# A change to a kernel

A Trainium2 kernel in Tile. Each change is traced through the code before it is run; then its result is given, and at the end why.

## The inputs

From the reference program:

~~~python
D_MODEL = 1024
BATCH = 1
SEQ = 1024
DEPTH = 2
N_MEM = 256
X_HEADS = 4
X_HEAD_DIM = 128
X_WIDTH = X_HEADS * X_HEAD_DIM
MLA_HEADS = 12
QK_NOPE = 128
QK_ROPE = 64
V_HEAD = 128
Q_LORA = 384
KV_LORA = 256
ROPE_THETA = 10000.0
MIX_WIDTH = MLA_HEADS * V_HEAD
INNER = MIX_WIDTH + X_WIDTH
RWKV_HEAD = 64
RWKV_HEADS = MIX_WIDTH // RWKV_HEAD
DECAY_LORA = 64
ICLR_LORA = 64
GN_EPS = 64e-5
NORM_EPS = 1e-6
Q_BLOCK = 128
N_MIXERS = 2
N_MLA = (DEPTH + 1) // 2
N_RWKV = DEPTH // 2
MLA_IN = Q_LORA + KV_LORA + QK_ROPE + X_WIDTH + INNER
RWKV_SHIFT = 3 * MIX_WIDTH + DECAY_LORA + ICLR_LORA
RWKV_IN = RWKV_SHIFT + X_WIDTH + INNER
kernel_name = 'hybrid_mla_rwkv7_memxattn_gated'
_first_inputs = setup_inputs
_narrow_inputs = setup_inputs
~~~

The reference program's inputs, by name, type and shape:

~~~text
x: float32 [1, 1024, 1024]
mem: float32 [1, 256, 1024]
positions: int32 [1, 1024]
norm_g: float32 [2, 1024]
mem_norm_g: float32 [2, 1024]
w_mem_kv: float32 [2, 1024, 1024]
w_in_mla: float32 [1, 1024, 3264]
mla_q_norm_g: float32 [1, 384]
mla_kv_norm_g: float32 [1, 256]
mla_w_uq: float32 [1, 384, 2304]
mla_w_ukv: float32 [1, 256, 3072]
w_in_rwkv: float32 [1, 1024, 7296]
rwkv_mu: float32 [1, 4736]
rwkv_w0: float32 [1, 1536]
rwkv_w2: float32 [1, 64, 1536]
rwkv_a0: float32 [1, 1536]
rwkv_a2: float32 [1, 64, 1536]
rwkv_k_k: float32 [1, 1536]
rwkv_k_a: float32 [1, 1536]
rwkv_r_k: float32 [1, 1536]
rwkv_gn_w: float32 [1, 1536]
rwkv_gn_b: float32 [1, 1536]
w_out: float32 [2, 2048, 1024]
final_g: float32 [1024]
~~~

## The kernel

This version passes the check below. Parts that the changes do not touch are left out, as marked.

~~~python
from contextlib import ExitStack
import numpy as np
import concourse.bass as bass
from concourse import mybir
F32 = mybir.dt.float32
F32R = mybir.dt.float32r
BF16 = mybir.dt.bfloat16
I32 = mybir.dt.int32
AF = mybir.ActivationFunctionType
ALU = mybir.AluOpType
AX = mybir.AxisListType
PSUM = bass.MemoryType.PSUM
DRAM = bass.MemoryType.DRAM
P = 128
T = 512
S = 1024
D = 1024
NH = 12
C0 = float(np.exp(-0.5))
S0 = (8, 8, 6)
B0 = 10
MH = (13, 14, 15, 16)
EG = 1
F0 = ((20, 4), (21, 4), (22, 4), (23, 8), (24, 13))
F1 = ((25, 12), (26, 16))
ATT_SCALE = float(192.0 ** -0.5)
MEM_SCALE = float(128.0 ** -0.5)
NEG = -1.0e30
TWO_PI = 6.283185307179586
HALF_PI = 1.5707963267948966
RC1 = 6.28125
RC2 = float(np.float32(round((TWO_PI - RC1) * 2.0**21) / 2.0**21))
RC3 = float(np.float32(TWO_PI - RC1 - RC2))
CCOL, CONES, CI, CB, CAM, CU = 0, 8, 136, 264, 392, 648
NCST = CU + 256
PNG, PMG, PFG, PQG, PKVG, PMU, PW0 = 0, 16, 32, 40, 43, 45, 82
PA0, PKK, PKA, PRK, PGW, PGB = PW0 + 12, PW0 + 24, PW0 + 36, PW0 + 48, PW0 + 60, PW0 + 72
NPRM = PW0 + 84
def interleave(*gens):
    live = [[0, n, g] for g, n in gens]
    while live:
        it = min(live, key=lambda x: (x[0] + 1) / x[1])
        it[0] += 1
        if next(it[2], "end") == "end":
            live.remove(it)
class Build:
    def __init__(self, tc, A, st):
        self.tc, self.nc, self.A = tc, tc.nc, A
        self.n = 0
        pool = lambda name, bufs, **kw: st.enter_context(tc.tile_pool(name=name, bufs=bufs, **kw))
        self.const = pool("const", 1)
        self.wp = pool("w", 4)
        self.w2p = pool("w2", 1)
        self.ws = pool("ws", 4)
        self.smp = pool("sm", 4)
        self.heap = pool("heap", 54)
        self.heap2 = pool("heap2", 12)
        self.mmp = pool("mmp", 2, space=PSUM)
        self.dram = pool("dram", 1, space=DRAM)
        self.ysp = [None, None]
        dt = lambda s: self.dram.tile([P, T], F32, tag=s, name=s)
        self.mkd = [[dt(f"mk{l}{i}") for i in range(2)] for l in range(2)]
        self.mvd = [[dt(f"mv{l}{i}") for i in range(2)] for l in range(2)]
        self.carry = [self.dram.tile([P, P], F32, tag=f"cr{p}", name=f"cr{p}") for p in range(NH)]
        self.setup()
    def name(self, s):
        self.n += 1
        return f"{s}_{self.n}"
    def g(self, shape=(P, T), dt=F32, s="g"):
        return self.heap.tile(list(shape), dt, tag="g", name=self.name(s))
    def e(self, s, dt=F32):
        return self.heap2.tile([P, T], dt, tag="e", name=self.name(s))
    def c(self, shape, dt, s):
        return self.const.tile(list(shape), dt, tag=s, name=s)
    def setup(self):
        nc, A = self.nc, self.A
        self.cst = self.c([P, NCST], F32, "cst")
        self.prm = self.c([P, NPRM], F32, "prm")
        nc.sync.dma_start(self.prm[:], A["prm"])
        nc.sync.dma_start(self.cst[:, :CI], A["cst"][:, :CI])
        self.ident = self.cst[:, CI : CI + P]
        self.ones = self.cst[:, CONES : CONES + P]
        self.bones = self.cst[:, CB : CB + P]
        self.col = lambda i: self.cst[:, CCOL + i : CCOL + i + 1]
        self.eps_n = self.col(1)
        self.eps_g = self.col(2)
        self.omu = self.c([P, 37], F32, "omu")
        nc.vector.tensor_scalar(self.omu[:], self.prm[:, PMU : PMU + 37], -1.0, 1.0, ALU.mult, ALU.add)
        self.oka = self.c([P, 12], F32, "oka")
        nc.vector.tensor_scalar(self.oka[:], self.prm[:, PKA : PKA + 12], -1.0, 1.0, ALU.mult, ALU.add)
    def pc(self, i):
        return self.prm[:, i : i + 1]
    def split(self, hi, lo, src):
        self.nc.scalar.copy(hi, src)
        self.nc.vector.tensor_sub(lo, src, hi.bitcast(F32))
    def split_scaled(self, src, scale, s):
        hi, lo = self.g(dt=F32R, s=s + "h"), self.g(dt=F32R, s=s + "l")
        self.nc.scalar.activation(hi[:], src, AF.Copy, scale=scale)
        self.nc.vector.scalar_tensor_tensor(lo[:], src, scale, hi[:].bitcast(F32), ALU.mult, ALU.subtract)
        return hi, lo
    def split_g(self, src, s):
        hi, lo = self.g(dt=F32R, s=s + "h"), self.g(dt=F32R, s=s + "l")
        self.split(hi[:], lo[:], src)
        return hi, lo
    def weights(self, src, cols=1024):
        nc = self.nc
        res = []
        for c in range(0, cols, T):
            n = min(T, cols - c)
            raw = self.wp.tile([P, T], F32, tag="wr", name=self.name("wr"))
            hi = self.ws.tile([P, T], F32R, tag="wh", name=self.name("wh"))
            lo = self.ws.tile([P, T], F32R, tag="wl", name=self.name("wl"))
            nc.sync.dma_start(raw[:, :n], src[:, c : c + n])
            nc.scalar.copy(hi[:, :n], raw[:, :n])
            nc.gpsimd.tensor_sub(lo[:, :n], raw[:, :n], hi[:, :n].bitcast(F32))
            res.append((hi, lo))
        return res
    def mm3(self, ps, a, b, start, stop):
        mm = self.nc.tensor.matmul
        mm(ps, a[0], b[0], start=start, stop=False)
        mm(ps, a[0], b[1], start=False, stop=False)
        mm(ps, a[1], b[0], start=False, stop=stop)
    def mmt(self):
        return self.mmp.tile([P, T], F32, tag="mm", name=self.name("mm"))
    def gemm(self, ps, w, x, K, cw=128):
        per = T // cw
        for k in range(K):
            hi, lo = w[k // per]
            o = (k % per) * cw
            self.mm3(ps, (hi[:, o : o + cw], lo[:, o : o + cw]), x[k], k == 0, k == K - 1)
    def squares(self, acc, x, N=T):
        nc = self.nc
        if acc is None:
            acc = self.g(s="sqa")
            nc.scalar.activation(acc[:, :N], x, AF.Square)
        else:
            sq = self.g(s="sqb")
            nc.scalar.activation(sq[:, :N], x, AF.Square)
            nc.vector.tensor_add(acc[:, :N], acc[:, :N], sq[:, :N])
        return acc
    def rstd(self, acc, width, aux, N=T):
        nc = self.nc
        ps = aux()
        nc.tensor.matmul(ps[:, :N], self.ones, acc[:, :N], start=True, stop=True)
        std = self.g(s="std")
        nc.scalar.activation(std[:, :N], ps[:, :N], AF.Sqrt, bias=self.eps_n, scale=1.0 / width)
        r = self.g(s="rstd")
        nc.vector.reciprocal(r[:, :N], std[:, :N])
        return r
    def normed(self, x, gcol, r, N=T):
        t = self.g(s="nrm")
        self.nc.vector.scalar_tensor_tensor(t[:, :N], x, self.pc(gcol), r[:, :N], ALU.mult, ALU.mult)
        return t
    def mem_norm(self, l, aux):
        nc, A = self.nc, self.A
        raw = []
        for i in range(4):
            t = self.g(s="memr")
            nc.sync.dma_start(t[:], A["memT"][:, i * T : (i + 1) * T])
            raw.append(t)
        half = lambda k: raw[k // 2][:, (k % 2) * 256 : (k % 2) * 256 + 256]
        acc = None
        for k in range(8):
            acc = self.squares(acc, half(k), 256)
        r = self.rstd(acc, D, aux, 256)
        ms = []
        for i in range(4):
            t = self.g(s="mn")
            for j in range(2):
                k = 2 * i + j
                nc.vector.scalar_tensor_tensor(
                    t[:, j * 256 : j * 256 + 256], half(k), self.pc(PMG + l * 8 + k), r[:, :256], ALU.mult, ALU.mult
                )
            hi, lo = self.split_g(t[:], "m")
            for j in range(2):
                ms.append((hi[:, j * 256 : j * 256 + 256], lo[:, j * 256 : j * 256 + 256]))
        return ms
    def mem_kv(self, l, ms):
        nc, A = self.nc, self.A
        mk, mv = [], []
        for h in range(4):
            if h % 2 == 0:
                mk.append(self.g([P, 2, 256], s="mk"))
            w = self.weights(A["wmk"][l, h])
            ps = self.mmt()
            self.gemm(ps[:, :256], w, ms, 8)
            nc.scalar.copy(mk[-1][:, h % 2, :], ps[:, :256])
        for cb in range(2):
            ws = self.weights(A["wmv"][l, cb, 0]) + self.weights(A["wmv"][l, cb, 1])
            ps = self.mmt()
            for mb in range(2):
                for k in range(8):
                    hi, lo = ws[k // 2]
                    o = (k % 2) * 256
                    m = tuple(x[:, mb * P : mb * P + P] for x in ms[k])
                    self.mm3(
                        ps[:, mb * 256 : mb * 256 + 256], m, (hi[:, o : o + 256], lo[:, o : o + 256]), k == 0, k == 7
                    )
            t = self.g(s="mv")
            nc.scalar.copy(t[:], ps[:])
            mv.append(t)
        for i, t in enumerate(mk):
            nc.sync.dma_start(self.mkd[l][i][:].rearrange("p (h m) -> p h m", h=2), t[:])
        for i, t in enumerate(mv):
            nc.sync.dma_start(self.mvd[l][i][:], t[:])
    def softmax(self, segs, out=None):
        nc = self.nc
        sm = self.smp.tile([P, 8], F32, tag="sm", name=self.name("sm"))
        n = len(segs)
        for i, (ps, own, _) in enumerate(segs):
            nc.vector.tensor_reduce(sm[:, i : i + 1], ps[:, :own], AX.X, ALU.max, negate=True)
        if n > 1:
            nc.vector.tensor_tensor(out=sm[:, 0:1], in0=sm[:, 0:1], in1=sm[:, 1:2], op=ALU.min)
        out = out or [self.g(s="p") for _ in segs]
        for i, (p, (ps, own, full)) in enumerate(zip(out, segs)):
            nc.scalar.activation(p[:, :own], ps[:, :own], AF.Exp, bias=sm[:, 0:1], accum_out=sm[:, 2 + i : 3 + i])
            if own < full:
                nc.gpsimd.memset(p[:, own:full], 0.0)
        if n > 1:
            nc.vector.tensor_tensor(out=sm[:, 2:3], in0=sm[:, 2:3], in1=sm[:, 3:4], op=ALU.add)
        nc.vector.reciprocal(sm[:, 4:5], sm[:, 2:3])
        for p, (ps, own, _) in zip(out, segs):
            nc.vector.tensor_scalar_mul(p[:, :own], p[:, :own], sm[:, 4:5])
        return out
    def mem_attn(self, l, h, q, s_tile, pt_tile, o_tile):
        nc = self.nc
        raw = self.g(s="mkr")
        nc.sync.dma_start(raw[:, :256], self.mkd[l][h // 2][:, h % 2 * 256 : h % 2 * 256 + 256])
        src = self.mvd[l][h // 2][:].rearrange("p (b c) -> p b c", b=2)[:, :, h % 2 * P : h % 2 * P + P]
        nc.sync.dma_start(raw[:, 256:].rearrange("p (b c) -> p b c", b=2), src)
        k = self.g(dt=F32R, s="mks")
        self.split(k[:, :256], k[:, 256:], raw[:, :256])
        k = (k[:, :256], k[:, 256:])
        v = self.g([P, 2, 2, P], F32R, s="mvs")
        self.split(v[:, 0], v[:, 1], raw[:, 256:].rearrange("p (b c) -> p b c", b=2))
        pr = []
        for j in range(4):
            ps = s_tile()
            self.mm3(ps[:, :256], (q[0][:, j * P : j * P + P], q[1][:, j * P : j * P + P]), k, True, True)
            if j % 2 == 0:
                p = self.g(s="mp")
            pr.append(p[:, j % 2 * 256 : j % 2 * 256 + 256])
            self.softmax([(ps, 256, 256)], [pr[j]])
        ps_o = o_tile()
        for mb in range(2):
            pt = pt_tile()
            for j in range(4):
                nc.tensor.transpose(pt[:, j * P : j * P + P], pr[j][:, mb * P : mb * P + P], self.ident)
            hl = self.split_g(pt[:], "mpt")
            self.mm3(ps_o[:], (v[:, 0, mb, :], v[:, 1, mb, :]), (hl[0][:], hl[1][:]), mb == 0, mb == 1)
        return ps_o
    def out_proj(self, l, hf, xin, fin, ring, tile, groups=((12, 16), (0, 4), (4, 8), (8, 12)), direct=None):
        nc, A = self.nc, self.A
        xs, acc = [], None
        for k0, k1 in groups:
            raw, ys = [], []
            for k in range(k0, k1):
                t = direct(k) if direct else None
                if t is None:
                    t = self.g(s="yr")
                    nc.sync.dma_start(t[:], self.ysp[l][k][hf][:])
                raw.append(t)
            for t in raw:
                hi, lo = ring(s="yh", dt=F32R), ring(s="yl", dt=F32R)
                self.split(hi[:], lo[:], t[:])
                ys.append((hi[:], lo[:]))
            c, n = k0 % 4 * P, (k1 - k0) * P
            for m in range(8):
                if k0 == groups[0][0]:
                    xs.append(self.g(s="xr"))
                    nc.sync.dma_start(xs[m][:], xin(m, hf))
                if n == T and m % 2 == 0:
                    ws = self.weights(A["wo"][l, k0 // 4, m // 2])
                elif n < T:
                    o = m % 2 * T + c
                    ws = self.weights(A["wo"][l, k0 // 4, m // 2][:, o : o + n], n) * 2
                ps = tile()
                self.gemm(ps[:], ws[m % 2 : m % 2 + 1], ys, k1 - k0)
                nc.vector.tensor_add(xs[m][:], ps[:], xs[m][:])
                if k0 == groups[-1][0]:
                    acc = self.squares(acc, xs[m][:])
                    fin(m, xs[m], acc)
                yield
    def norm_split(self, xs, acc, gcol, aux, second=0):
        nc = self.nc
        r = self.rstd(acc, D, aux)
        for k, x in enumerate(xs):
            nc.vector.scalar_tensor_tensor(x[:], x[:], self.pc(gcol + k), r[:], ALU.mult, ALU.mult)
            hi, lo = ((self.e if k < second else self.g)(s=s, dt=F32R) for s in ("xnh", "xnl"))
            self.split(hi[:], lo[:], x[:])
            yield hi[:], lo[:]
    def layer0(self):
        nc, A, tc = self.nc, self.A, self.tc
        with ExitStack() as st:
            pool = lambda name, bufs, **kw: st.enter_context(tc.tile_pool(name=name, bufs=bufs, **kw))
            lp = pool("l0", 1)
            psb = pool("l0b", 3, space=PSUM)
            pst = pool("l0t", 2, space=PSUM)
            pso = pool("l0o", 1, space=PSUM)
            b_tile = lambda: psb.tile([P, T], F32, tag="b", name=self.name("b"))
            t_tile = lambda: pst.tile([P, T], F32, tag="pt", name=self.name("pt"))
            o_tile = lambda: pso.tile([P, T], F32, tag="po", name=self.name("po"))
            tl = lambda shape, dt, s: lp.tile(list(shape), dt, tag=s, name=s)
            xn, rx = [], []
            def load_x(hf):
                raws = [self.g(s="x") for _ in range(8)]
                for k, t in enumerate(raws):
                    nc.sync.dma_start(t[:], A["xT"][k * P : k * P + P, hf * T : hf * T + T])
                yield
                acc, xs = None, []
                xn.append(xs)
                for k, t in enumerate(raws):
                    hi, lo, g = self.g(dt=F32R, s="xh"), self.g(dt=F32R, s="xl"), self.pc(PNG + k)
                    nc.scalar.activation(hi[:], t[:], AF.Copy, scale=g)
                    nc.vector.scalar_tensor_tensor(lo[:], t[:], g, hi[:].bitcast(F32), ALU.mult, ALU.subtract)
                    acc = self.squares(acc, t[:])
                    xs.append((hi[:], lo[:]))
                    if k == 7:
                        rx.append(self.rstd(acc, D, b_tile))
                    yield
            def proj(i, hfs=(0, 1)):
                w = self.weights(A["wu0"][i])
                res = []
                for hf in hfs:
                    ps = self.mmt()
                    self.gemm(ps[:], w, xn[hf], 8)
                    t = self.e("u")
                    nc.vector.tensor_mul(t[:], ps[:], rx[hf][:])
                    res.append(t)
                return res
            raw = [[None] * 6 for _ in range(2)]
            def low(hf):
                for i in range(6):
                    w = self.weights(A["wu0"][i])
                    ps = self.mmt()
                    self.gemm(ps[:], w, xn[hf], 8)
                    t = raw[hf][i] = self.e("c")
                    nc.scalar.copy(t[:], ps[:])
                    nc.vector.tensor_mul(t[:], t[:], rx[hf][:])
                    yield
            def lora(i0, n, gcol, hf, alloc):
                acc = None
                for t in raw[hf][i0 : i0 + n]:
                    acc = self.squares(acc, t[:])
                r = self.rstd(acc, n * P, b_tile)
                res = []
                for i, t in enumerate(raw[hf][i0 : i0 + n]):
                    nc.vector.scalar_tensor_tensor(t[:], t[:], self.pc(gcol + i), r[:], ALU.mult, ALU.mult)
                    hi, lo = (alloc(f"c{x}{i0 + i}{hf}") for x in "hl")
                    self.split(hi[:], lo[:], t[:])
                    res.append((hi[:], lo[:]))
                return res
            cos, sin = tl([P, S], F32, "cos"), tl([P, S], F32, "sin")
            def tables(hf):
                pi = self.heap.tile([P, T], I32, tag="g", name=self.name("pos"))
# ... lines 356 to 360 left out
                ni = self.heap.tile([P, T], I32, tag="g", name=self.name("ni"))
# ... lines 362 to 374 left out
            def rope(q, hf):
                sl = slice(hf * T, hf * T + T)
                sw, t = self.g(s="rs"), self.g(s="rt")
                for b in range(4):
                    nc.sync.dma_start(sw[32 * b : 32 * b + 32, :], q[32 * (b ^ 1) : 32 * (b ^ 1) + 32, :])
                nc.vector.tensor_mul(t[:], q[:], cos[:, sl])
                nc.gpsimd.tensor_mul(sw[:], sw[:], sin[:, sl])
                nc.vector.tensor_add(t[:], t[:], sw[:])
                return t
            idb, msk = tl([P, P], BF16, "idb"), tl([P, P], BF16, "msk")
            self.ysp[0] = [[self.dram.tile([P, T], F32, tag=f"y0_{k}_{hf}", name=f"y0_{k}_{hf}") for hf in range(2)] for k in range(16)]
            gsp = [[self.dram.tile([P, T], F32, tag=f"g0_{k}_{hf}", name=f"g0_{k}_{hf}") for hf in range(2)] for k in range(16)]
            cq, ckv, kr = [], [], []
            def lows(hf):
                cq.append(lora(0, 3, PQG, hf, lambda s: tl([P, T], F32R, s)))
                yield
                ckv.append(lora(3, 2, PKVG, hf, lambda s: self.g(dt=F32R, s=s)))
                yield
                kr.append(self.split_g(rope(raw[hf][5], hf)[:], "kr"))
                yield
            for _ in load_x(0):
                pass
            later = load_x(1)
            next(later)
# ... lines 399 to 406 left out
            )
            interleave((later, 8), (steps, 4))
            def gate(m):
                res = proj(10 + m)
                for t in res:
                    nc.scalar.activation(t[:], t[:], AF.Silu)
                return res
# ... lines 414 to 426 left out
            def gates():
                for m in range(12):
                    for hf, t in enumerate(gate(m)):
                        nc.sync.dma_start(gsp[m][hf][:], t[:])
                    yield
            tables(0)
            steps = low(1)
            interleave((steps, 3), (lows(0), 3))
            ms, early = [], gates()
            def memory():
                ms.extend(self.mem_norm(0, b_tile))
                yield
                tables(1)
                yield
            interleave((steps, 3), (memory(), 2))
            for _ in range(2):
                next(early)
            self.mem_kv(0, ms)
            interleave((mem_heads(), 16), (early, 10), (lows(1), 9))
            heads = [dict() for _ in range(NH)]
            def project(h):
                hp, hd = h // 2, heads[h]
                rot = []
                if h % 2 == 0:
                    w = self.weights(A["wuq"][12 + hp], 384)
                    hd["qr"], heads[h + 1]["qr"] = [], []
                    for hf in range(2):
                        ps = self.mmt()
                        self.gemm(ps[:], w, cq[hf], 3)
                        q = self.g(s="rq")
                        nc.scalar.activation(q[:], ps[:], AF.Copy, scale=ATT_SCALE)
                        rot.append(rope(q, hf))
                        yield
                hd["qn"], hd["kn"] = [], []
                w = self.weights(A["wuq"][h], 384)
                for hf in range(2):
                    ps = self.mmt()
                    self.gemm(ps[:], w, cq[hf], 3)
                    hd["qn"].append(self.split_scaled(ps[:], ATT_SCALE, "qn"))
                    yield
                w = self.weights(A["wkn"][h], 256)
                for hf in range(2):
                    ps = self.mmt()
                    self.gemm(ps[:], w, ckv[hf], 2)
                    hd["kn"].append(self.split_g(ps[:], "kn"))
                    yield
# ... lines 473 to 480 left out
                if h % 2 == 0:
                    w = self.weights(A["wv"][hp], 512)[0]
                    hd["v"] = heads[h + 1]["v"] = []
                    for tb in range(4):
                        ps = self.mmt()
                        for j in range(2):
                            t0 = (tb % 2 * 2 + j) * P
# ... lines 488 to 498 left out
            def scores(h, gq):
# ... lines 500 to 503 left out
                for j in range(2):
# ... lines 505 to 509 left out
                    for kh in range((nk + T - 1) // T):
                        k0 = kh * T
                        full = min(T, nk - k0)
                        n = min(T, max(own - k0, 256))
                        kn = hd["kn"][kh]
                        ps = b_tile()
# ... lines 516 to 519 left out
                        mm(o, qs, kr[kh][0][:, :n], start=False, stop=False)
                        last = k0 + full == nk
                        mm(o, qs, kr[kh][1][:, :n], start=False, stop=not last)
                        if last:
                            mm(ps[:, own - k0 - P : own - k0], idb[:], msk[:], start=False, stop=True)
                        segs.append((ps, min(T, own - k0), full))
                    res.append(self.softmax(segs, [self.e("p") for _ in segs]))
                return res
# ... lines 528 to 557 left out
            def attend():
                tasks = [(h, gq) for h in range(NH) for gq in range(4)]
                ahead = 2
                prs = [scores(*t) for t in tasks[:ahead]]
                for i, t in enumerate(tasks):
                    if i + ahead < len(tasks):
                        prs.append(scores(*tasks[i + ahead]))
                    yield
                    values(*t, prs[i])
                    yield
            for _ in project(0):
                pass
            for _ in project(1):
                pass
            att = attend()
            for h in range(NH):
# ... lines 574 to 577 left out
                for _ in nxt:
                    pass
    def layer1(self, x1, first, second):
        nc, A, tc = self.nc, self.A, self.tc
        with ExitStack() as st:
            pool = lambda name, bufs, **kw: st.enter_context(tc.tile_pool(name=name, bufs=bufs, **kw))
# ... lines 584 to 590 left out
            a_tile = lambda: psa.tile([P, T], F32, tag="a", name=self.name("a"))
            b_tile = lambda: psb.tile([P, T], F32, tag="b", name=self.name("b"))
            c_tile = lambda: psc.tile([P, T], F32, tag="c", name=self.name("c"))
            y_tile = lambda: psy.tile([P, T], F32, tag="y", name=self.name("y"))
            x_tile = lambda: psx.tile([P, T], F32, tag="x", name=self.name("mm"))
            tl = lambda shape, dt, s: lp.tile(list(shape), dt, tag=s, name=s)
# ... lines 597 to 600 left out
            nc.vector.memset(prev[:], 0.0)
            ARs = [tl([P, 8, 256], F32, f"AR{i}") for i in range(3)]
            XTs = [tl([P, 8, 64], F32, f"XT{i}") for i in range(2)]
            U2 = tl([P, 4, P], F32, "U2")
            for t in ARs + XTs + [U2]:
                nc.gpsimd.memset(t[:], 0.0)
            self.ysp[1] = [[self.dram.tile([P, T], F32, tag=f"y1_{k}_{hf}", name=f"y1_{k}_{hf}") for hf in range(2)] for k in range(16)]
            am = self.cst[:, CAM : CAM + 256]
            env = dict(rmask=rmask, am=am, ip=ip, a_tile=a_tile, b_tile=b_tile, c_tile=c_tile, y_tile=y_tile)
            xns, twa = [None, None], [tl([P, T], F32R, f"twa{i}") for i in range(2)]
            items = [dict(AR=ARs[i % 3], XT=XTs[i % 2], U2=U2, p=i % NH, hf=i // NH, twa=twa) for i in range(2 * NH)]
            def proj(i, hf, tile=self.mmt):
                w = self.weights(A["wu1"][i])
                ps = tile()
                self.gemm(ps[:], w, xns[hf], 8)
                return ps
            def shifted(i, hf):
                ps = proj(i, hf)
                t = self.g(s="u")
                nc.scalar.activation(t[:], ps[:], AF.Copy, scale=self.omu[:, i : i + 1])
                mu = self.pc(PMU + i)
                nc.vector.scalar_tensor_tensor(t[:, 1:], ps[:, : T - 1], mu, t[:, 1:], ALU.mult, ALU.add)
                pv = prev[:, i : i + 1]
                nc.vector.scalar_tensor_tensor(t[:, 0:1], pv, mu, t[:, 0:1], ALU.mult, ALU.add)
                if hf == 0:
                    nc.vector.tensor_copy(pv, ps[:, T - 1 :])
                return t
            def begin(hf):
                def load(k):
                    t = self.g(s="x1")
                    nc.sync.dma_start(t[:], x1(k, 1))
                    return t
                xs = first[0][0] if hf == 0 else map(load, range(8))
                xns[hf] = []
                for x in self.norm_split(xs, first[hf][1], PNG + 8, a_tile, 6 * hf):
                    xns[hf].append(x)
                    yield
            def low_rank(hf):
                wa, (tw, ta) = shifted(36, hf), twa
                nc.scalar.activation(wa[0:64, :], wa[0:64, :], AF.Tanh)
                nc.scalar.copy(tw[0:64, :], wa[0:64, :])
                nc.scalar.copy(ta[64:128, :], wa[64:128, :])
                nc.vector.tensor_sub(tw[64:128, :], wa[0:64, :], tw[0:64, :].bitcast(F32))
                nc.vector.tensor_sub(ta[0:64, :], wa[64:128, :], ta[64:128, :].bitcast(F32))
            def gate(m, hf, tile=self.mmt):
                ps = proj(41 + m, hf, tile)
                sg = self.g(s="sg")
                nc.scalar.activation(sg[:], ps[:], AF.Silu)
                return sg
            def gated(m, hf, mix, sg):
                nc.vector.tensor_mul(sg[:], mix, sg[:])
                nc.sync.dma_start(self.ysp[1][m][hf][:], sg[:])
            def project(i):
                d = items[i]
                for j, n in enumerate("rkv"):
                    d[n] = shifted(12 * j + d["p"], d["hf"])
                    yield
            def early_gates(*its):
                for i in its:
                    items[i]["sg"] = gate(items[i]["p"], items[i]["hf"])
                    yield
            def scan(i):
                d = items[i]
                if "sg" not in d:
                    d["sg"] = gate(d["p"], d["hf"])
                    yield
                yield from self.scan(d, env)
                nc.sync.dma_start(self.ysp[1][d["p"]][d["hf"]][:], d["sg"][:])
                yield
            def mem_head(h, hf):
                ps = proj(37 + h, hf, x_tile)
                q = self.split_scaled(ps[:], MEM_SCALE, "qm")
                yield
                sg = gate(12 + h, hf, x_tile)
                yield
                po = self.mem_attn(1, h, (q[0][:], q[1][:]), a_tile, a_tile, x_tile)
                gated(12 + h, hf, po[:], sg)
            def memory():
                self.mem_kv(1, self.mem_norm(1, a_tile))
                yield
            def finish(hf):
                res = [[], None]
                def fin(m, t, acc):
                    res[0].append(t)
                    res[1] = acc
                groups = ((12, 16), (0, 4), (4, 8)) + (((8, 12),) if hf == 0 else ((8, 10), (10, 11), (11, 12)))
                direct = lambda k: items[NH + k]["sg"] if hf == 1 and 8 <= k < 12 else None
                yield from self.out_proj(1, hf, x1, fin, self.g, lambda: (self.mmt if now[0] >= N else x_tile)(), groups, direct)
                r = self.rstd(res[1], D, self.mmt)
                for m, x in enumerate(res[0]):
                    nc.vector.scalar_tensor_tensor(x[:], x[:], self.pc(PFG + m), r[:], ALU.mult, ALU.mult)
                    nc.sync.dma_start(A["out"][m * P : m * P + P, hf * T : hf * T + T], x[:])
                yield
            def part(gen, n):
                for _ in range(n):
                    next(gen, None)
                    yield
            N, now = 2 * NH, [0]
            stages = [(project, 4), (lambda i: self.prep(items[i], env), 18), (lambda i: self.invert(items[i], env), 13), (scan, 13)]
            extra = {1: [(memory(), 1)]}
            add = lambda step, gen, n: extra.setdefault(step, []).append((gen, n + 1))
            for step, n in enumerate(S0):
                add(step, part(second, n), n)
            halves = [finish(0), finish(1)]
            for h in range(4):
                add(8 + h, mem_head(h, 0), 3)
                add(MH[h], mem_head(h, 1), 3)
            add(NH - 1, early_gates(9, 10, 11), 3)
            if EG:
                add(N - 1, early_gates(21, 22, 23), 3)
            for step, n in F0:
                add(step, part(halves[0], n), n)
            for step, n in F1:
                add(step, part(halves[1], n), n)
            interleave((part(second, B0), B0), (begin(0), 8))
            low_rank(0)
            other = begin(1)
            add(NH - 1, part(other, 6), 6)
            for step in range(N + 3):
                now[0] = step
                if step == NH:
                    for _ in other:
                        pass
                gens = []
                for i, (f, n) in reversed(list(enumerate(stages))):
                    if 0 <= step - i < N:
                        gens.append((f(step - i), n))
                interleave(*gens, *extra.get(step, []))
                if step == NH:
                    low_rank(1)
            for g in halves:
                for _ in g:
                    pass
    def prep(self, d, env):
        p, r, k, v, AR = (d[x] for x in ("p", "r", "k", "v", "AR"))
        twa = d["twa"]
        rmask, am, a_tile = (env[x] for x in ("rmask", "am", "a_tile"))
        nc = self.nc
        mm = nc.tensor.matmul
        V, G, ACT = nc.vector, nc.gpsimd, nc.scalar
        ck = lambda t: t[:].rearrange("p (c t) -> p c t", t=64)
        w2, wh, wl = (self.w2p.tile([P, 256], dt, tag=s, name=self.name(s)) for s, dt in (("w2", F32), ("w2h", F32R), ("w2l", F32R)))
        nc.sync.dma_start(w2[:], self.A["w2a2"][p])
        ACT.copy(wh[:], w2[:])
        G.tensor_sub(wl[:], w2[:], wh[:].bitcast(F32))
        sig, a = self.g(s="sig"), self.g(s="a")
        for j, (t, bias) in enumerate(((sig, PW0), (a, PA0))):
            ps = a_tile()
            mm(ps[:], wh[:, j * P : j * P + P], twa[j][:], start=True, stop=False)
            mm(ps[:], wl[:, j * P : j * P + P], twa[j][:], start=False, stop=True)
            ACT.activation(t[:], ps[:], AF.Sigmoid, bias=self.pc(bias + p))
        yield
        sq = self.g(s="sq")
        ACT.activation(sq[:], k[:], AF.Square, scale=self.pc(PKK + p))
        ps = a_tile()
        for i in range(4):
            mm(ps[:, 2 * i : 2 * i + 2], sq[:, i * P : i * P + P], self.bones[:, 32:96:32], start=True, stop=True)
        n = self.smp.tile([P, 8], F32, tag="n", name=self.name("n"))
        V.tensor_scalar_max(n[:], ps[:, 0:8], 1e-24)
        ACT.activation(n[:], n[:], AF.Sqrt)
        V.reciprocal(n[:], n[:])
        V.tensor_copy(sq[:].rearrange("p (i v) -> p i v", v=64), n[:].unsqueeze(2).broadcast_to([P, 8, 64]))
        ps = a_tile()
        for i in range(4):
            nc.tensor.transpose(ps[:, i * P : i * P + P], sq[:, i * P : i * P + P], self.ident)
        yield
        kk = sq
        V.scalar_tensor_tensor(kk[:], k[:], self.pc(PKK + p), ps[:], ALU.mult, ALU.mult)
        rk = self.g(s="rk")
        V.tensor_scalar(rk[:], a[:], self.pc(PKA + p), self.oka[:, p : p + 1], ALU.mult, ALU.add)
        G.tensor_mul(k[:], rk[:], k[:])
        G.tensor_mul(a[:], a[:], kk[:])
        yield
        V.scalar_tensor_tensor(rk[:], r[:], self.pc(PRK + p), k[:], ALU.mult, ALU.mult)
        ps = a_tile()
        mm(ps[:], self.bones, rk[:], start=True, stop=True)
        bonus = rk
# ... lines 778 to 784 left out
        f = self.smp.tile([P, 16], F32, tag="f", name=self.name("f"))
# ... lines 786 to 795 left out
        BK = [self.g([P, 4, P], s="BK") for _ in range(2)]
        SAV, BKT, AM = [], [], []
# ... lines 798 to 805 left out
        yield
        ps = a_tile()
        for i in range(4):
            nc.tensor.transpose(ps[:, i * P : i * P + P], v[:, i * P : i * P + P], self.ident)
# ... lines 810 to 815 left out
        for i in range(2):
            yield
            ps = a_tile()
            for j in range(4):
                nc.tensor.transpose(ps[:, j * P : j * P + P], BK[i][:, j, :], self.ident)
# ... lines 821 to 823 left out
        for i in range(4):
            yield
            ps = a_tile()
            for j in range(2):
                c = 2 * i + j
# ... lines 829 to 835 left out
        sysd = self.dram.tile([2, 16, 32, 32], F32, tag=f"sys{p % 2}", name=self.name("sysd"))
# ... lines 837 to 848 left out
    def invert(self, d, env):
# ... lines 850 to 854 left out
        V, G, ACT = nc.vector, nc.gpsimd, nc.scalar
        As = ip.tile([P, 32, 32], F32, tag="As", name=self.name("As"))
# ... lines 857 to 860 left out
        U = ip.tile([P, 32, 8], F32, tag="U", name=self.name("U"))
        tmp = ip.tile([P, 32, 8], F32, tag="tmp", name=self.name("tmp"))
        E = V
# ... lines 864 to 900 left out
        ps = b_tile()
# ... lines 902 to 914 left out
        ps = b_tile()
# ... lines 916 to 920 left out
    def scan(self, d, env):
# ... lines 922 to 924 left out
        mm = nc.tensor.matmul
        V, G, ACT = nc.vector, nc.gpsimd, nc.scalar
        ck = lambda t: t[:].rearrange("p (c t) -> p c t", t=64)
        S0 = self.g([P, 4, P], s="S0")
        cur = S0[:, 0, :]
        if hf == 0:
            G.memset(cur, 0.0)
        else:
            nc.sync.dma_start(cur, self.carry[p][:])
            V.tensor_scalar_mul(cur, cur, f[:, 8:9])
        Y = self.g([P, 4, P], s="yT")
        for i in range(2):
            py = y_tile()
            for j in range(4):
                c = i * 4 + j
                AMc = AM[c // 2][:, c % 2, :]
                pg = c_tile()
                mm(pg[:, :P], AMc[64:128, 0:P], SAV[i][64:128, j, :], start=True, stop=False)
                mm(pg[:, :P], AR[:, c, 0:P], cur, start=False, stop=True)
                gm = self.smp.tile([P, P], F32, tag="gm", bufs=2, name=self.name("gm"))
                V.tensor_mul(gm[:], pg[:, :P], self.bones)
                pa = c_tile()
                mm(pa[0:64, :P], XT[:, c, :], gm[:], start=True, stop=True)
                V.tensor_copy(SAV[i][0:64, j, :], pa[0:64, :P])
                pn = c_tile()
                mm(pn[:, :P], BKT[i][:, j, :], SAV[i][:, j, :], start=True, stop=True)
                o = j * P
                mm(py[:, o : o + P], AR[:, c, P:256], cur, start=True, stop=False)
                mm(py[:, o : o + P], AMc[:, P:256], SAV[i][:, j, :], start=False, stop=True)
                fc = f[:, c : c + 1]
                sc = self.smp.tile([P, P], F32, tag="sc", bufs=3, name=self.name("sc"))
                ACT.activation(sc[:], cur, AF.Copy, scale=fc)
                cur = S0[:, (c + 1) % 4, :]
                V.scalar_tensor_tensor(cur, pn[:, :P], fc, sc[:], ALU.mult, ALU.add)
                if c == 7 and hf == 0:
                    nc.sync.dma_start(self.carry[p][:], cur)
                yield
            src = py[:].rearrange("p (a c f) -> p a c f", a=2, c=2)
            for b in range(2):
                for hd in range(2):
                    ACT.copy(
                        Y[b * 64 : b * 64 + 64, 2 * i : 2 * i + 2, hd * 64 : hd * 64 + 64],
                        src[hd * 64 : hd * 64 + 64, :, b, hd * 64 : hd * 64 + 64],
                    )
        yg = Y[:].rearrange("p i (h v) -> p (i h) v", h=2)
        m = self.smp.tile([P, 16], F32, tag="m", name=self.name("m"))
        wide = lambda x: x.unsqueeze(2).broadcast_to([P, 8, 64])
        V.tensor_reduce(m[:, 0:8], yg, AX.X, ALU.add)
        V.scalar_tensor_tensor(yg, wide(m[:, 0:8]), -1.0 / 64, yg, ALU.mult, ALU.add)
        ys = self.g([P, 8, 64], s="ys")
        ACT.activation(ys[:], yg, AF.Square)
        V.tensor_reduce(m[:, 8:16], ys[:], AX.X, ALU.add)
        ACT.activation(m[:, 8:16], m[:, 8:16], AF.Sqrt, bias=self.eps_g, scale=1.0 / 64)
        V.reciprocal(m[:, 8:16], m[:, 8:16])
        G.tensor_tensor(out=yg, in0=yg, in1=wide(m[:, 8:16]), op=ALU.mult)
        ps = y_tile()
        for i in range(4):
            nc.tensor.transpose(ps[:, i * P : i * P + P], Y[:, i, :], self.ident)
        sg = d["sg"]
        V.scalar_tensor_tensor(bonus[:], ps[:], self.pc(PGW + p), bonus[:], ALU.mult, ALU.add)
        V.scalar_tensor_tensor(sg[:], bonus[:], self.pc(PGB + p), sg[:], ALU.add, ALU.mult)
def trunk(tc, A):
    with ExitStack() as st:
        b = Build(tc, A, st)
        nc = b.nc
        b.layer0()
        x1d = [[b.dram.tile([P, T], F32, tag=f"x1_{m}_{hf}", name=f"x1_{m}_{hf}") for hf in range(2)] for m in range(8)]
        xT = lambda m, hf: A["xT"][m * P : m * P + P, hf * T : hf * T + T]
        x1 = lambda m, hf: x1d[m][hf][:]
        first = [[[], None], [[], None]]
        def keep(hf):
            def fin(m, t, acc):
                nc.sync.dma_start(x1(m, hf), t[:])
                first[hf][0].append(t)
                first[hf][1] = acc
            return fin
        halves = [b.out_proj(0, hf, xT, keep(hf), b.e, b.mmt) for hf in range(2)]
        for _ in halves[0]:
            pass
        b.layer1(x1, first, halves[1])
def host_constants():
    f = np.float32
    c = np.zeros((P, NCST), f)
    i = np.arange(P)
    c[:, CI : CI + P] = np.eye(P)
    c[:, CONES : CONES + P] = 1.0
    blk = (i[:, None] // 64 == i[None, :] // 64).astype(f)
    c[:, CB : CB + P] = blk
    s, t = i % 64, i % 64
    c[:, CAM : CAM + P] = s[:, None] < t[None, :]
    c[:, CAM + P : CAM + 256] = s[:, None] <= t[None, :]
    u = np.zeros((P, 32, 8), f)
    for p in range(P):
        for n in range(8):
            u[p, 4 * n + p % 4, n] = 1.0
    c[:, CU : CU + 256] = u.reshape(P, 256)
    freq = np.power(10000.0, (-np.arange(0, 64, 2, dtype=f) / f(64)).astype(np.float64)).astype(f)
    c[:, CCOL] = np.tile(freq, 4)
    c[:, CCOL + 1] = 1e-6
    c[:, CCOL + 2] = 64e-5
    c[:, CCOL + 3] = HALF_PI
    c[:, CCOL + 4] = np.where(i % 64 < 32, -1.0, 1.0)
    return c
def layout(inp):
    a = {k: np.asarray(v) for k, v in inp.items()}
    con = np.ascontiguousarray
    def blocks(w, cw=128):
        K, N = w.shape[0] // P, w.shape[1] // cw
        return con(w.reshape(K, P, N, cw).transpose(2, 1, 0, 3).reshape(N, P, K * cw))
    d = {}
    d["xT"] = con(a["x"][0].T)
    d["memT"] = con(a["mem"][0].T.reshape(8, P, 256).transpose(1, 0, 2).reshape(P, 2048))
    d["pos"] = con(a["positions"].reshape(1, S))
    eo = np.concatenate([np.arange(0, 64, 2), np.arange(1, 64, 2)])
    w = a["w_in_mla"][0]
    cols = np.concatenate([np.arange(640), 640 + eo, 640 + eo, np.arange(704, 3264)])
    d["wu0"] = blocks(w[:, cols])
    w = a["mla_w_uq"][0].reshape(384, NH, 192)
    nope = w[:, :, :128].reshape(384, NH * P)
    rope = w[:, :, 128:][:, :, eo].reshape(384, NH * 64)
    d["wuq"] = blocks(np.concatenate([nope, rope], axis=1))
    w = a["mla_w_ukv"][0].reshape(256, NH, 256)
    d["wkn"] = blocks(w[:, :, :128].reshape(256, NH * P))
    d["wv"] = blocks(w[:, :, 128:].reshape(256, NH * P), 256)
    wm = a["w_mem_kv"]
    d["wmk"] = np.stack([blocks(wm[l][:, :512]) for l in range(2)])
    d["wmv"] = con(np.stack([blocks(wm[l][:, 512:], 256) for l in range(2)]).reshape(2, 2, P, 2, 1024).transpose(0, 1, 3, 2, 4))
    wo = np.stack([blocks(a["w_out"][l]) for l in range(2)])
    d["wo"] = con(wo.reshape(2, 4, 2, P, 4, 512).transpose(0, 4, 1, 3, 2, 5).reshape(2, 4, 4, P, 1024))
    d["wu1"] = blocks(a["w_in_rwkv"][0])
    w2, a2 = (a["rwkv_" + n][0].reshape(64, NH, P).transpose(1, 0, 2) for n in ("w2", "a2"))
    d["w2a2"] = con(np.concatenate([np.concatenate([x, x], axis=1) for x in (w2, a2)], axis=2))
    vecs = [a["norm_g"][0], a["norm_g"][1], a["mem_norm_g"][0], a["mem_norm_g"][1], a["final_g"], a["mla_q_norm_g"][0],
            a["mla_kv_norm_g"][0], a["rwkv_mu"][0]]
    vecs += [a["rwkv_" + n][0] for n in ("w0", "a0", "k_k", "k_a", "r_k", "gn_w", "gn_b")]
    d["prm"] = con(np.concatenate([v.reshape(-1, P).T for v in vecs], axis=1))
    d["cst"] = host_constants()
    return d
def kernel(**inputs):
    import concourse.bacc as bacc
    import concourse.tile as tile
    from concourse.bass_utils import run_bass_kernel_spmd
    nc = bacc.Bacc("TRN2", target_bir_lowering=False, num_devices=1)
    arrays, aps = {}, {}
    for name, a in layout(inputs).items():
        key = f"in_{name}_dram"
        arrays[key] = a
        aps[name] = nc.dram_tensor(key, a.shape, mybir.dt.from_np(a.dtype), kind="ExternalInput").ap()
    aps["out"] = nc.dram_tensor("out_0_dram", (D, S), F32, kind="ExternalOutput").ap()
    with tile.TileContext(nc) as tc:
        trunk(tc, aps)
    r = run_bass_kernel_spmd(nc, [arrays], core_ids=[0])
    return np.ascontiguousarray(r.results[0]["out_0_dram"].T).reshape(1, S, D)
~~~

## The check

Each version is built for the chip and then run in the instruction-level simulator with its race detector on. The run must end, and the outputs must be finite and agree with the reference within bounds. A version can fail by a data race, a semaphore race, a deadlock, NaN or inf, wrong values, a read of memory that it has not written, or a refusal by the build. The simulator fills memory that was never written with NaN and refuses most reads of bytes that still belong to an earlier tile. Tile gives a tile its slot at its first write; tiles of one tag take their slots in the order in which the code first writes them, while other ready work may be reordered; a deadlock over slots is found when the kernel is built.

## Change 1, to the kernel above

~~~diff
--- before.py
+++ after.py
@@ -17,8 +17,8 @@
 D = 1024
 NH = 12
 C0 = float(np.exp(-0.5))
-S0 = (8, 8, 6)
-B0 = 10
+S0 = (8,8,8)
+B0 = 8
 MH = (13, 14, 15, 16)
 EG = 1
 F0 = ((20, 4), (21, 4), (22, 4), (23, 8), (24, 13))
@@ -675,9 +675,6 @@
                 yield
                 po = self.mem_attn(1, h, (q[0][:], q[1][:]), a_tile, a_tile, x_tile)
                 gated(12 + h, hf, po[:], sg)
-            def memory():
-                self.mem_kv(1, self.mem_norm(1, a_tile))
-                yield
             def finish(hf):
                 res = [[], None]
                 def fin(m, t, acc):
@@ -697,7 +694,7 @@
                     yield
             N, now = 2 * NH, [0]
             stages = [(project, 4), (lambda i: self.prep(items[i], env), 18), (lambda i: self.invert(items[i], env), 13), (scan, 13)]
-            extra = {1: [(memory(), 1)]}
+            extra = {}
             add = lambda step, gen, n: extra.setdefault(step, []).append((gen, n + 1))
             for step, n in enumerate(S0):
                 add(step, part(second, n), n)
@@ -999,8 +996,13 @@
                 first[hf][1] = acc
             return fin
         halves = [b.out_proj(0, hf, xT, keep(hf), b.e, b.mmt) for hf in range(2)]
-        for _ in halves[0]:
-            pass
+        def memory():
+            ms = b.mem_norm(1, b.mmt)
+            yield
+            yield
+            b.mem_kv(1, ms)
+            yield
+        interleave((halves[0], 32), (memory(), 5))
         b.layer1(x1, first, halves[1])
 def host_constants():
     f = np.float32
~~~

### Trace

**Step 1. The hunks in order.**
- `S0 = (8,8,8)`, `B0 = 8`: the share of `halves[1]` (the second `out_proj` of layer 0) run before and during steps 0 to 2 of layer 1.
- The local `memory()` of `layer1` goes. It ran `mem_norm(1, a_tile)` and `mem_kv(1, ...)`.
- `extra = {}`: nothing is queued at step 1 except `part(second, 8)`.
- `trunk` gets `memory()` with `b.mmt` as aux, and `interleave((halves[0], 32), (memory(), 5))` replaces the plain loop. Touched: tag "g" (54 slots), "e" (12), "wr" / "wh" / "wl" (4 each), PSUM tag "mm" (2), DRAM `mkd[1]`, `mvd[1]`.

**Step 2. Does `halves[1]` still finish?** `out_proj` yields once per `m`, with 4 groups of 8: 32 yields. Before: 10 + 8 + 8 + 6 = 32. After: 8 + 8 + 8 + 8 = 32. The last `fin` precedes yield 32, so `first[1]` is complete at the end of step 2. Its reader `begin(1)` starts at step 11 through `add(NH - 1, part(other, 6), 6)`. The count closes.

**Step 3. Heap slots with the new shares.** The last group's four `yr` tiles are now loaded during step 2 instead of step 1. At that point `xns[0]` holds 16 and the `xs` list holds 8, with the four `yr` tiles on top, and they are gone once `self.split(hi[:], lo[:], t[:])` has run in the same trip. Items 0 to 2 add their own tiles, but parts of `prep` are left out, so the exact total cannot be formed. Growth is four transient tiles, while step 1 loses all of `mem_norm`'s tiles. Nothing here points to a failure.

**Step 4. Who writes `mkd[1]` and `mvd[1]` before they are read?** `mem_kv(1, ms)` ends with the DMAs into `self.mkd[l][i]` and `self.mvd[l][i]`. The reader is `mem_attn(1, ...)` at step 8 or later, after `trunk` has drained the interleave. The names are the same tracked DRAM tiles, so the read follows the write.

**Step 5. Is `b.mmt` a legal aux?** `rstd` calls `ps = aux()`, a matmul writes `ps[:, :N]` with N = 256, and ScalarE reads it. The shape is [128, 512] fp32, 2 KiB, one bank. Every user of "mm" in this phase finishes writing and reading its tile before its yield, so two slots are enough for that tag on its own.

**Step 6. The interleave by hand.** A generator's key is (trips + 1) / n, and the smallest goes first, with ties to the earlier entry.
- `halves[0]` runs trips 1 to 6 (6/32 = 0.1875). Then 7/32 = 0.219 exceeds 1/5, and `memory` trip 1 runs `mem_norm`.
- Trips 7 to 12 (12/32 = 0.375). Then 13/32 = 0.406 exceeds 2/5, and `memory` trip 2 goes only from the first bare yield to the second.
- Trips 13 to 19 (19/32 = 0.594). Then 20/32 = 0.625 exceeds 3/5, and `memory` trip 3 runs `b.mem_kv(1, ms)`.

Trips 17, 18 and 19 are m = 0, 1 and 2 of the third group. So `mem_kv` is written between m = 2 and m = 3.

**Step 7. What does `out_proj` hold across that yield?** Every group in `halves[0]` has n = 512 = T, so `if n == T and m % 2 == 0:` loads `ws = self.weights(...)`: two chunks, hence two "wh" and two "wl" tiles. m = 2 uses `ws[0:1]`. m = 3 uses `ws[1:2]`. After trip 19 the first pair can be released, but the second pair is pending until trip 20. One of four "wh" slots and one of four "wl" slots stay taken while `mem_kv` is issued.

**Step 8. What does `mem_kv` need?** In the first loop each head takes two chunks and consumes them in `self.gemm`; three free slots serve it. Then comes
`ws = self.weights(A["wmv"][l, cb, 0]) + self.weights(A["wmv"][l, cb, 1])`, four chunks. With `hi, lo = ws[k // 2]`, mb = 0 reads chunks 0 to 3 and mb = 1 reads all four again. Chunk 0 is last read at mb = 1, k = 1, after chunk 3 is needed at mb = 0, k = 6. Therefore all four are live together, and with the pending tile of step 7 that makes five "wh" tiles for `self.ws = pool("ws", 4)`.

**Step 9. Can reordering release the pending tile first?** That needs the m = 3 gemm of `out_proj` to run early. Its `ps = tile()` is an "mm" tile written in code order after both `ps` tiles of the `cb` loop. First writes within a tag keep code order, so the cb = 1 tile must be written first. Its first matmul needs cb = 1 chunk 0, whose "wh" tile comes after cb = 0 chunk 3. The cycle is: cb = 0 chunk 3 waits for a slot; the slot waits for m = 3; m = 3 waits for the cb = 1 `ps`; that waits for cb = 1 chunk 0; that waits for cb = 0 chunk 3.

**Step 10. Can mb = 1 run ahead and release chunk 0?** Both mb halves write the same `ps` tile, one bank, through TensorE. The Trainium skill's PSUM page states that a matmul opening a group clears the written bits of the whole bank over its quadrants. Starting mb = 1 while mb = 0 is unfinished would make mb = 0's later products overwrite its sum, and the bank-level order of two TensorE writes keeps them in queue order. That exit is closed.

**Step 11. Did the earlier placement meet the same demand?** There `memory()` had key 1/1 in step 1 and won its tie with the ninth trip of `part`, after 10 + 8 + 8 = 26 trips. Trip 26 is m = 1 of the last group, an odd m, so both weight chunks had been consumed and four slots were free. The new position, after 19 trips, is an even m; that is the difference.

**Step 12. Weighing.** The DRAM hand-over, the PSUM aux and the trip counts close. The weight pool does not: five live "wh" tiles meet four slots, with a cycle through the "mm" order. It depends on code order rather than on timing, so a slot deadlock is to be expected while the kernel is built, before any value is computed.

Verdict before the run: it deadlocks (chance of passing: 4 in 100).

### Result

The version deadlocked.

~~~text
DeadlockException: Deadlock detected!
Tile U_2581_11723 (needed by I-11725, InstTensorCopy from kernel.py::861) is waiting for a slot of tag 'U' of pool 'l1i' (bufs=1); all of that tag's slots are held by U_2453_11103.
Tile w2_2565_11666 (needed by I-11669, InstDMACopy from kernel.py::740) is waiting for a slot of tag 'w2' of pool 'w2' (bufs=1); all of that tag's slots are held by w2_2445_11085.
Tile w2h_2446_11086 (needed by I-11089, InstTensorCopy from kernel.py::741) is waiting for a slot of tag 'w2h' of pool 'w2' (bufs=1); all of that tag's slots are held by w2h_2343_10644.
Tile wh_2108_9524 (needed by I-9527, InstTensorCopy from kernel.py::114) is waiting for a slot of tag 'wh' of pool 'ws' (bufs=4); all of that tag's slots are held by wh_2065_9332, wh_2099_9506, wh_2102_9512, wh_2105_9518.
Tile wr_2121_9598 (needed by I-9601, InstDMACopy from kernel.py::113) is waiting for a slot of tag 'wr' of pool 'w' (bufs=4); all of that tag's slots are held by wr_2107_9523, wr_2112_9580, wr_2115_9586, wr_2118_9592.
If the tiles on a line above must be live at the same time, raise bufs= for their tag or give some of them another tag.
  line 1076, in kernel: with tile.TileContext(nc) as tc:
~~~

## Trying a fix

Steps 7 to 9 found this fault: `wh_2065` is the pending second chunk for m = 3; `wh_2099`, `wh_2102`, `wh_2105` and waiting `wh_2108` are the cb = 0 quartet. A repair must start `mem_kv` after an even trip; moving it costs no extra slot.

~~~diff
--- before.py
+++ after.py
@@ -1003,5 +1003,5 @@
             b.mem_kv(1, ms)
             yield
-        interleave((halves[0], 32), (memory(), 5))
+        interleave((halves[0], 32), (memory(), 4))
         b.layer1(x1, first, halves[1])
 def host_constants():
~~~

With n = 4 the memory trips follow 8, 16 and 24 trips of `halves[0]`, so `mem_kv` starts after m = 7 of the third group. Every earlier weight chunk has its readers issued, and the quartet fits four slots. `ms` adds eight heap tiles beside eight `xs`, which is modest. The remaining risk is heap order in layer 1 under the new shares, with left-out lines in `prep`; the first deadlock could have hidden it. Chance of passing: 87 in 100.

The patched version passed the check.

The patched version passed, which confirms that the new count for `memory()` frees the weight slots. It was not run on a chip. The patch cures the fault for the check: the change keeps its shares and its place in `trunk`; `mem_norm` moves from after trip 6 to after trip 8, and `mem_kv` from after trip 19 to after trip 24. The cause's "must start `mem_kv` after an even trip" is too strong: a fifth slot for "wh" and "wl", if SBUF has room for it, or one chunk loaded per m, would also remove this cycle. The fifth slot was not run.

## Why change 1 failed

Deciding rule, from the check's text: tiles of one tag are first written in the order in which the code writes them. It bars the pending chunk's reader, whose `mm` tile comes later in that order. The message does not name `mm`; that link comes from the code. Before the change, `mem_kv` began after 26 trips over three `part` calls (10 + 8 + 8), with no weight chunk pending.

On a chip. The build stops while the instructions are being ordered, so no program exists and nothing reaches a chip.

The trace in hindsight. Steps 6 to 9 decided it, and the run of the patched version agrees: with the landing point moved to 24 trips, the same four slots suffice. Step 11's 26 trips recount correctly.

Step 10 rests on TensorE queue order for two groups in one bank; the deadlock shows that no such escape was taken. Step 3 leaned on left-out parts of `prep`, and it did not count the `mem_norm` tiles moved into `trunk`. No wait on tag "g" is listed in the message, and the patched version passed with the new shares.

To carry over. When a generator that needs several slots of a tag at once is interleaved with one that yields while it still holds tiles of that tag, find the exact trip at which it lands and add the slots still pending to those it needs. If the sum exceeds the tag's slots, check whether the first-write order of every tag they share lets the pending ones be released.
